# A change to a kernel

A Trainium2 kernel in Tile. Each change is traced through the code before it is run; then its result is given, and at the end why.

## The inputs

From the reference program:

~~~python
D_MODEL = 1024
BATCH = 1
SEQ = 256
DEPTH = 2
GRID_W = 64
CTX_LEN = 256
N_MIXERS = 3
RMS_EPS = 1e-6
ADA_CHUNKS = 6
D_RNN = D_MODEL
RG_BLOCK_W = 256
RG_BLOCKS = D_RNN // RG_BLOCK_W
CONV_WIDTH = 4
CONV_PAD = (2, 1)
LRU_C = 8.0
NA_HEAD_DIM = 64
NA_HEADS = D_MODEL // NA_HEAD_DIM
NA_ROWS_MAX = 8
NA_COLS = 16
FT_GROUPS = 4
FT_GROUP_W = D_MODEL // FT_GROUPS
D_FF = 7 * D_MODEL // 2
N_EXPERTS = 8
TOP_K = 2
kernel_name = "hybrid_rglru_natten_fnet_moe_dit"
_drawn_inputs = setup_inputs
def setup_inputs(seed: int = 0) -> dict:
    key = jax.random.key(seed)
    ks = jax.random.split(key, 32)
    (n_a, n_b, n_c), n_dense, n_moe = _layer_counts(DEPTH)
    d = D_MODEL
    def nrm(k, shape, s):
        return jax.random.normal(k, shape, jnp.float32) * s
    u = jax.random.uniform(ks[11], (n_a, 2, D_RNN), jnp.float32, 0.9, 0.999)
    a0 = u ** (1.0 / LRU_C)
    rg_lambda = jnp.log(a0) - jnp.log1p(-a0)
    return {
        "x": nrm(ks[0], (BATCH, SEQ, d), 1.0),
        "c": nrm(ks[1], (BATCH, d), 1.0),
        "ctx": nrm(ks[2], (BATCH, CTX_LEN, d), 1.0),
        "c_ctx": nrm(ks[3], (d,), 1.0),
        "ada_w": nrm(ks[4], (DEPTH, d, ADA_CHUNKS * d), 0.5 * d ** -0.5),
        "ada_b": nrm(ks[5], (DEPTH, ADA_CHUNKS * d), 0.02),
        "norm_g": 1.0 + nrm(ks[6], (DEPTH, 2, d), 0.1),
        "rg_w_in": nrm(ks[7], (n_a, d, 2 * D_RNN), d ** -0.5),
        "rg_conv_w": nrm(ks[8], (n_a, CONV_WIDTH, D_RNN), CONV_WIDTH ** -0.5),
        "rg_conv_b": nrm(ks[9], (n_a, D_RNN), 0.02),
        "rg_wa": nrm(ks[10], (n_a, 2, RG_BLOCKS, RG_BLOCK_W, RG_BLOCK_W), RG_BLOCK_W ** -0.5),
        "rg_ba": nrm(ks[12], (n_a, 2, D_RNN), 0.02),
        "rg_wi": nrm(ks[13], (n_a, 2, RG_BLOCKS, RG_BLOCK_W, RG_BLOCK_W), RG_BLOCK_W ** -0.5),
        "rg_bi": nrm(ks[14], (n_a, 2, D_RNN), 0.02),
        "rg_lambda": rg_lambda,
        "rg_w_out": nrm(ks[15], (n_a, D_RNN, d), D_RNN ** -0.5),
        "na_w_qkv": nrm(ks[16], (n_b, d, 3 * d), d ** -0.5),
        "na_q_g": 1.0 + nrm(ks[17], (n_b, NA_HEAD_DIM), 0.1),
        "na_k_g": 1.0 + nrm(ks[18], (n_b, NA_HEAD_DIM), 0.1),
        "na_rpb": nrm(ks[19], (n_b, NA_HEADS, 2 * NA_ROWS_MAX - 1, 2 * NA_COLS - 1), 0.1),
        "na_w_o": nrm(ks[20], (n_b, d, d), d ** -0.5),
        "ft_w_out": nrm(ks[21], (n_c, d, d), d ** -0.5),
        "ffn_w_gu": nrm(ks[22], (n_dense, d, 2 * D_FF), d ** -0.5),
        "ffn_w_down": nrm(ks[23], (n_dense, D_FF, d), D_FF ** -0.5),
        "moe_router": nrm(ks[24], (n_moe, d, N_EXPERTS), d ** -0.5),
        "moe_w_gu": nrm(ks[25], (n_moe, N_EXPERTS, d, 2 * D_FF), d ** -0.5),
        "moe_w_down": nrm(ks[26], (n_moe, N_EXPERTS, D_FF, d), D_FF ** -0.5),
    }
def setup_inputs(seed=0):
    import zlib
    import numpy as np
    out = dict(_drawn_inputs(seed))
    spreads = {}
    factors = {'rg_ba': 8.0, 'rg_bi': 8.0, 'na_q_g': 8.0, 'na_k_g': 8.0, 'na_rpb': 28.758}
    for name, (base, spread) in spreads.items():
        noise = np.random.default_rng([zlib.crc32(name.encode()), seed]).standard_normal(out[name].shape)
        drawn = base * np.exp(spread * noise) if base else spread * noise
        out[name] = jnp.asarray(drawn.astype(out[name].dtype))
    for name, factor in factors.items():
        out[name] = (out[name] * factor).astype(out[name].dtype)
    return out
~~~

## The kernel

This version passes the check below. Parts that the changes do not touch are left out, as marked.

~~~python
from contextlib import ExitStack
from functools import partial
import numpy as np
import concourse.bass as bass
import concourse.tile as tile
from concourse import bacc as _bacc
from concourse import mybir
from concourse.bass import ds
from concourse.bass_utils import run_bass_kernel_spmd
F32 = mybir.dt.float32
F32R = mybir.dt.float32r
I32 = mybir.dt.int32
AF = mybir.ActivationFunctionType
OP = mybir.AluOpType
AX = mybir.AxisListType
PSUM = bass.MemoryType.PSUM
P = 128
D = 1024
KT = D // P
T = 256
NT = 2 * T
FF = 3584
FT = FF // P
NE = 8
HEADS = 16
# ... lines 26 to 46 stand in the diff
            self.q.dma_start(r[:, :width], src)
            self.t[self.dma] = [r, None, None, pool]
            self.dma += 1
    def _split(self, n):
        self._dma()
        while self.spl < min(n, self.dma):
# ... lines 53 to 71 stand in the diff
        self.raw += self.whole
        self.whole = []
        self._split(i + self.split)
        assert self.spl > i
# ... lines 76 to 81 stand in the diff
        return r[:, :w]
def build(tc, a, out):
    nc = tc.nc
    with tc.tile_pool(name="k", bufs=1) as kp, tc.tile_pool(name="raw", bufs=4) as rawp, \
            tc.tile_pool(name="hi", bufs=2) as hip, tc.tile_pool(name="lo", bufs=2) as lop, \
            tc.tile_pool(name="sm", bufs=4) as sp, tc.tile_pool(name="xp", bufs=8) as xp, tc.tile_pool(name="ps", bufs=8, space=PSUM) as pp, ExitStack() as stack:
        up = stack.enter_context(tc.tile_pool(name="u", bufs=NU))
        def X(name, dt=F32):
            t = xp.tile([P, 512], dt, name=name, tag="x")
            return t
        def U(name, dt=F32):
            nonlocal up
            t = up.tile([P, 512], dt, name=name, tag="u")
            return t
        def PS(name):
            t = pp.tile([P, 512], F32, name=name, tag="p")
            return t
        def small(name, shape, dt=F32):
            t = sp.tile(shape, dt, name=name)
            return t
        act, tt, stt, ts = nc.scalar.activation, nc.vector.tensor_tensor, nc.vector.scalar_tensor_tensor, nc.vector.tensor_scalar
        mm = nc.tensor.matmul
        def mm3(ps, wl, wr, first, last):
            (lh, ll), (rh, rl) = wl, wr
            mm(ps, lhsT=lh, rhs=rh, start=first, stop=False)
# ... lines 107 to 113 stand in the diff
        cst = kp.tile([P, 4, P], F32, name="cst")
        ones, ident, tri, iota = (cst[:, i] for i in range(4))
        cT = kp.tile([P, KT, 2], F32, name="cT")
        cz = kp.tile([P, KT, 32], F32, name="cz")
        mod = kp.tile([P, 2, 6, KT, 2], F32, name="mod")
        A = kp.tile([P, 4, KT, 2], F32, name="A")
        rt = kp.tile([P, KT, NE], F32, name="rt")
        zp = [kp.tile([P, 2, T + 4], F32, name=f"zp{i}", tag=f"s{i}") for i in range(2)]
        qz = [kp.tile([P, 2, T], F32R, name=f"qz{i}", tag=f"s{i + 2}") for i in range(2)]
        def col(i, n=1):
            return cols[:, i:i + n]
# ... lines 125 to 144 stand in the diff
        for q in range(4):
            for i in range(7):
                order.append(("up", 7 * q + i))
                if i == 0 and q:
                    order.append(("down", q - 1))
        order.append(("down", 3))
        left = list(range(24))
# ... lines 152 to 160 stand in the diff
                for j in range(4):
# ... lines 162 to 168 stand in the diff
            add("wv", a["w_v"][i])
        for i in range(4):
            add("wo", a["w_o"][i])
# ... lines 172 to 175 left out
                if e or c:
                    for i in range(2):
                        add("mdown", a["m_down"][e if c else e - 1, 2 * ((c - 1) % 7) + i])
# ... lines 179 to 184 stand in the diff
            nc.sync.dma_start(t, a["xT"][:, k])
            x.append(t)
# ... lines 187 to 202 stand in the diff
                acc = small("acc", [P, 1])
                scr = U("scr")
                nc.vector.tensor_tensor_reduce(scr, raw[:, :512], scb[:, v, :512], 1.0, adab[:, l, c, f:f + 1],
                                               op0=OP.mult, op1=OP.add, accum_out=acc)
                scr = U("scr")
                nc.vector.tensor_tensor_reduce(scr, raw[:, 512:], scb[:, v, 512:], 1.0, acc,
                                               op0=OP.mult, op1=OP.add, accum_out=mod[:, l, c, f, v:v + 1])
        def set_A(n, f0, f1, vs=slice(0, 2)):
            l, i = divmod(n, 2)
            nv = vs.stop - vs.start
            g = cols[:, C_G + n * KT + f0:C_G + n * KT + f1].unsqueeze(2).to_broadcast([P, f1 - f0, nv])
            stt(A[:, n, f0:f1, vs], mod[:, l, 3 * i + 1, f0:f1, vs], 1.0, g, op0=OP.add, op1=OP.mult)
# ... lines 215 to 368 stand in the diff
                nc.gpsimd.tensor_tensor(i, i, z[f], op=OP.mult)
                t = U("th")
                c = d * KT + f
                act(t, e, AF.Tanh, scale=c4[:, c:c + 1])
                act(e, e, AF.Exp, scale=cm8[:, c:c + 1])
# ... lines 374 to 384 stand in the diff
                else:
# ... lines 386 to 407 stand in the diff
            ps = ada_ps[g]
            for k in range(4 * (n % 2), 4 * (n % 2) + 4):
                raw = W.get("ada0c")
                for j in range(4):
                    mm(ps[32 * j:32 * j + 32, :], lhsT=cz[:, k], rhs=raw[:, 512 * j:512 * j + 512], start=k == 0, stop=k == KT - 1,
                       tile_position=(0, 32 * j), skip_group_check=True)
            if n % 2 == 0:
                return
            s = U("adas")
            act(s, ps, AF.Copy)
            pm = PS("pm")
            for i in range(4):
                mm(pm[:, 8 * i:8 * i + 8], lhsT=s[:, P * i:P * i + P], rhs=col(C_SEL8, 8), start=True, stop=True)
            pv = pm[:, :32].rearrange("p (i c h v) -> p c h i v", i=4, c=2, h=2)
            for c in range(2):
# ... lines 423 to 478 stand in the diff
                ps = PS("po")
                for k in range(KT):
                    o = k * 256 + m * P
# ... lines 482 to 503 stand in the diff
                    w2 = W.get("up")
                    pg, pu = PS("pg"), PS("pu")
                    for ps, o in ((pg, 0), (pu, P)):
                        for k in range(KT):
                            mm3(ps, [w[:, k * 256 + o:k * 256 + o + P] for w in w2], hs[k], k == 0, k == KT - 1)
# ... lines 509 to 516 left out
                if ada_left and i >= 1:
                    raw = W.get("ada1")
# ... lines 519 to 521 left out
                    if c == 1 and f == 6:
                        set_A(2, 0, KT)
                    if c == 4 and f == 6:
                        set_A(3, 0, KT, slice(1, 2))
            else:
                if i == 3:
# ... lines 528 to 533 stand in the diff
                        ps = PS("pd")
                        for k in range(7):
                            o = k * 256 + m * P
                            mm3(ps, [w[:, o:o + P] for w in w2], hf[7 * i + k], k == 0, k == 6)
# ... lines 538 to 564 stand in the diff
                ps = PS("pk")
                for k in range(KT):
                    o = k * 256 + m * P
                    mm3(ps, [w[:, o:o + P] for w in w2], hs[k], k == 0, k == KT - 1)
                pk.append(ps)
        kraw, qraw, sqs = [], [], []
        pss = PS("ssk")
        for f in range(KT):
            t = X("kraw")
            act(t, pk[f], AF.Copy)
            sq = U("sq")
# ... lines 576 to 580 left out
        act(s, pss, AF.Sqrt, scale=1.0 / 64, bias=col(C_EPS))
        nc.vector.reciprocal(rk, s)
        psq = PS("ssq")
        for j in range(4):
            w2 = W.get("wq")
# ... lines 586 to 601 left out
        ts(qg8, col(C_QG), 0.125, None, op0=OP.mult)
# ... lines 603 to 611 left out
        ks, biases, scores, probs, pts, vs, os_ = {}, {}, {}, {}, {}, [[None] * 2 for _ in range(4)], {}
# ... lines 613 to 657 left out
        def turned(h):
            pr = probs.pop(h)
            pts[h] = []
            for j in range(2):
                ps = PS("ptt")
                for kk in range(2):
                    for qt in range(2):
                        o = kk * T + qt * P
                        nc.tensor.transpose(ps[:, o:o + P], pr[qt][0][:, (2 * j + kk) * P:(2 * j + kk + 1) * P], ident)
                pts[h].append(ps)
# ... lines 668 to 728 left out
        up = stack.enter_context(tc.tile_pool(name="m", bufs=NM))
        W.raw += [stack.enter_context(tc.tile_pool(name="raw2", bufs=NR))] * NR
        W.hi += [stack.enter_context(tc.tile_pool(name="hi2", bufs=2))] * 2
        W.lo += [stack.enter_context(tc.tile_pool(name="lo2", bufs=2))] * 2
        W.split, W.third = 4, 7
# ... lines 734 to 744 left out
        nrm = Norm(3, (1,))
        pl = [PS("pl") for _ in range(2)]
        def project(d, w2):
            ps = PS("po")
            for k in range(KT):
                o = k * 256 + (d % 2) * P
                mm3(ps[:, :T], [w[:, o:o + P] for w in w2], (os_[k][:, :T], os_[k][:, T:]), k == 0, k == KT - 1)
# ... lines 752 to 758 stand in the diff
            for q in range(2):
                mm(pl[q][:, :NE], lhsT=t[:, q * P:(q + 1) * P], rhs=rt[:, d], start=d == 0, stop=d == KT - 1)
                nc.tensor.transpose(ps[:, q * P:(q + 1) * P], t[:, q * P:(q + 1) * P], ident)
            for q in range(2):
                act(ht[q][d // 4][:, (d % 4) * P:(d % 4 + 1) * P], ps[:, q * P:(q + 1) * P], AF.Copy)
        rs = kp.tile([P, 4], F32, name="rs")
        xa = {}
        for d in range(KT):
            if d % 2 == 0:
                W.split = 4 if d < 6 else 3
                w2 = W.get("wo")
# ... lines 770 to 774 left out
        W.split = 4
# ... lines 776 to 781 left out
        gates = kp.tile([P, 2, NE], F32, name="gates")
# ... lines 783 to 786 left out
        wk = U("wk")[:, :2 * NE * NE].rearrange("p (q e o) -> p q e o", q=2, e=NE)
# ... lines 788 to 790 left out
        tt(wk2, lo_, le, op=OP.is_equal)
        tt(wk, lo_, le, op=OP.is_gt)
        tt(wk2, wk2, a_lt(cols, NE).unsqueeze(1).to_broadcast([P, 2, NE, NE]), op=OP.mult)
        tt(wk, wk, wk2, op=OP.add)
        nc.vector.tensor_reduce(rank, wk, axis=AX.X, op=OP.add)
        rank = rank.rearrange("p q e -> p (q e)")
        ts(sel, rank, 2.0, None, op0=OP.is_lt)
        ps = PS("pp")
# ... lines 799 to 802 left out
        ts(posf, rank, 2.0, BIG, op0=OP.is_ge, op1=OP.mult)
# ... lines 804 to 878 left out
        def down_chunk(weights, turned, py, c, back=None, y=None, between=None):
# ... lines 880 to 900 left out
        def gated(p, back, y):
            hi = U("yhi", F32R)
            lo = U("ylo", F32R)
            act(hi, p, AF.Copy, scale=back[1])
            stt(lo, p, back[1], hi.bitcast(F32), op0=OP.mult, op1=OP.subtract)
            y.append((hi, lo))
# ... lines 907 to 1027 left out
def add_expert(add, up, down, e):
# ... lines 1029 to 1032 left out
    for c in range(7):
        if c < 6:
            for i in range(4):
                add("mup", src(up, 4 * (c + 1) + i))
        for i in range(2):
            add("mdown", src(down, 2 * c + i))
# ... lines 1039 to 1045 stand in the diff
}
def _rows(w):
    k, n = w.shape
    return w.reshape(k // P, P, n).transpose(1, 0, 2)
def _pairs(w, step=256):
# ... lines 1051 to 1055 left out
def _kloc(rpb):
# ... lines 1057 to 1062 left out
    ri = np.where(inside, r[None] - r[:, None] + rmax - 1, 0)
# ... lines 1064 to 1066 left out
def _layout(x, c, ctx, c_ctx, ada_w, ada_b, norm_g, rg_w_in, rg_conv_w, rg_conv_b, rg_wa, rg_ba, rg_wi, rg_bi, rg_lambda,
            rg_w_out, na_w_qkv, na_q_g, na_k_g, na_rpb, na_w_o, ffn_w_gu, ffn_w_down, moe_router, moe_w_gu, moe_w_down):
    f = np.float32
    o = {}
    o["xT"] = np.concatenate([ctx[0], x[0]], 0).reshape(NT, KT, P).transpose(2, 1, 0)
# ... lines 1072 to 1087 stand in the diff
    o["router"] = _rows(moe_router[0])
    head = 2 * np.arange(KT)[None, :, None] + (np.arange(P) // 64)[:, None, None]
    sel = (head == np.arange(P)[None, None]).astype(f)
    o["selS"] = sel.reshape(P, 2, 512)
# ... lines 1092 to 1098 stand in the diff
    o["w_xz"] = wi[:, :768].reshape(4, 2, P, 768).transpose(0, 2, 1, 3).reshape(4, P, 1536)
    o["w_xzb"] = _pairs(wi[:, 768:1024])[0]
    o["w_gz"] = _pairs(wi[:, 1024:])
    g = np.stack([rg_wa[0], rg_wi[0]], 1)
    o["w_gate"] = g.reshape(2, 2, 4, 2, P, 256).transpose(2, 4, 0, 1, 3, 5).reshape(4, P, 2048)
    o["w_out"] = _pairs(rg_w_out[0])
    up = ffn_w_gu[0].reshape(KT, P, 2, FT, P)
# ... lines 1106 to 1134 left out
~~~

## The check

Each version is built for the chip and then run in the instruction-level simulator with its race detector on. The run must end, and the outputs must be finite and agree with the reference within bounds. A version can fail by a data race, a semaphore race, a deadlock, NaN or inf, wrong values, a read of memory that it has not written, or a refusal by the build. The simulator fills memory that was never written with NaN and refuses most reads of bytes that still belong to an earlier tile. Tile gives a tile its slot at its first write; tiles of one tag take their slots in the order in which the code first writes them, while other ready work may be reordered; a deadlock over slots is found when the kernel is built. The race detector takes semaphore waits and drains, with what follows from them, as order. Queue order serves between TensorE's matmuls and transposes, except in the row-tile case below; on another engine it does not order a compute instruction's write after an earlier compute instruction's read, whatever the distance. It also counts as data races, when nothing orders them, two engines on one PSUM bank and 32-partition quadrant, reads included; two matmuls from different row tiles of one tiling mode into one bank and quadrant; and two Pool instructions in which different Q7 cores both read or both write the same 16 partitions, the cores being counted from each operand's start partition. A wait on an engine's compute instruction covers its earlier compute instructions. Most reads of SBUF or PSUM bytes last written under another tensor's name are refused, padding included.

## Change 1, to the kernel above

~~~diff
--- before.py
+++ after.py
@@ -26,21 +26,32 @@
 EPS = 1e-6
 BIG = 4096.0
 C_ADAB, C_G, C_CW, C_CB, C_BA, C_BI, C_LAM, C_QG, C_KG, C_EPS = 0, 96, 128, 160, 168, 184, 200, 216, 217, 218
-C_SEL4, C_SEL8 = 219, 223
+C_SEL2, C_SEL8 = 219, 223
 C_LT = 231
 NCOL = C_LT + 64
 GENERAL = True
 MANUAL = True
 STEPS = [('operands', 4), ('score', 3), ('maxima', 3), ('exps', 2), ('turned', 1), ('values', 0), ('values_split', -1),
          ('normed', 2), ('turned_split', 1), ('scaled', 2)]
+STOP = False
+SPLIT_MODE = 'poolhi'
+MAN = False
+MIXER = "decay0 in0 conv0 conv1 zsplit0 gz0 conv2 conv3 conv4 conv5 conv6 conv7 zsplit1 ada0 gate0 gelu0 gz1 ada1 coef0 gelu1 scan0 zsplit2 gate1 gated0 gz2 coef1 gelu2 scan1 zsplit3 gate2 gated1 ada2 coef2 scan2 gate3 gated2 gz3 coef3 scan3 gelu3 gated3 ada3"
 NU, NM, NR, LEAD = 51, 8, 7, 3
+class Cut:
+    def __init__(self, parts):
+        self.parts = parts
+    def __getitem__(self, at):
+        o = at[1].start or 0
+        return self.parts[o // 512][:, o % 512:at[1].stop - o // 512 * 512]
 class Weights:
     def __init__(self, nc, raw, hi, lo, plan, q, split):
         self.nc, self.raw, self.hi, self.lo, self.plan, self.q, self.split = nc, list(raw), hi, lo, plan, q, split
         self.i = self.dma = self.spl = 0
         self.t, self.whole, self.third = {}, [], 0
+        self.end = len(plan)
     def _dma(self):
-        while self.raw and self.dma < len(self.plan):
+        while self.raw and self.dma < self.end:
             key, src, width, split = self.plan[self.dma]
             pool = self.raw.pop(0)
             r = pool.tile([P, 2048], F32, name="raw", tag="raw")
@@ -53,19 +64,34 @@
             key, src, width, split = self.plan[self.spl]
             if split:
                 t = self.t[self.spl]
+                if split == "cut":
+                    t[1], t[2] = (Cut([self.part("w", F32R) for _ in range(4)]) for _ in range(2))
+                    for j in range(0, 2048, 512):
+                        s = slice(j, j + 512)
+                        self.nc.scalar.activation(t[1][:, s], t[0][:, s], AF.Copy)
+                        self.nc.vector.tensor_tensor(t[2][:, s], t[0][:, s], t[1][:, s].bitcast(F32), op=OP.subtract)
+                    self.raw.append(t[3])
+                    self.spl += 1
+                    self._dma()
+                    continue
                 k = self.spl % len(self.hi)
                 hi = self.hi[k].tile([P, 2048], F32R, name="whi", tag="whi")
                 lo = self.lo[k].tile([P, 2048], F32R, name="wlo", tag="wlo")
-                if split == "pool":
+                if split == "poolhi":
                     self.nc.gpsimd.tensor_scalar(hi[:, :width], t[0][:, :width], 1.0, 0.0, op0=OP.mult, op1=OP.add)
                 else:
                     self.nc.scalar.activation(hi[:, :width], t[0][:, :width], AF.Copy)
-                eng = self.nc.gpsimd if self.third and self.spl % self.third == 0 else self.nc.vector
+                eng = self.nc.gpsimd if split == "pool" or self.third and self.spl % self.third == 0 else self.nc.vector
                 eng.tensor_tensor(lo[:, :width], t[0][:, :width], hi[:, :width].bitcast(F32), op=OP.subtract)
                 t[1], t[2] = hi, lo
                 self.raw.append(t[3])
             self.spl += 1
             self._dma()
+    def split_next(self):
+        n = self.spl
+        while not self.plan[n][3]:
+            n += 1
+        self._split(n + 1)
     def get(self, key):
         i = self.i
         assert self.plan[i][0] == key, (self.plan[i][0], key)
@@ -76,6 +102,8 @@
         self.i += 1
         r, hi, lo, pool = self.t.pop(i)
         w = self.plan[i][2]
+        if self.plan[i][3] == "cut":
+            return hi, lo
         if self.plan[i][3]:
             return hi[:, :w], lo[:, :w]
         self.whole = [pool]
@@ -107,7 +135,7 @@
             mm(ps, lhsT=lh, rhs=rl, start=False, stop=False)
             mm(ps, lhsT=ll, rhs=rh, start=False, stop=last)
         def pool_copy(out, x):
-            nc.gpsimd.tensor_scalar(out, x, 1.0, 0.0, op0=OP.mult, op1=OP.add)
+            return nc.gpsimd.tensor_scalar(out, x, 1.0, 0.0, op0=OP.mult, op1=OP.add)
         def split_lo(lo, x, hi):
             tt(lo, x, hi.bitcast(F32), op=OP.subtract)
         cols = kp.tile([P, NCOL], F32, name="cols")
@@ -125,20 +153,17 @@
         plan = []
         def add(key, src, width=2048, split=True):
             plan.append((key, src, width, split))
-        for half in range(2):
-            for i in range(4):
-                add(f"ada{half}", a["ada0"][half, i], split=False)
-            for i in (2 * half, 2 * half + 1):
-                add("xz", a["w_xz"][i], 1536)
-        add("xz", a["w_xzb"])
-        mixer_order = [("gz", 0), ("ada", 0), ("gate", 0), ("gz", 1), ("ada", 1), ("gate", 1), ("gz", 2), ("gate", 2), ("ada", 2),
-                       ("gate", 3), ("gz", 3), ("ada", 3)]
-        for what, n in mixer_order:
-            if what == "ada":
+        for q in range(4):
+            add("xz", a["w_xz"][q], 1536)
+        for step in MIXER.split():
+            what, n = step[:-1], int(step[-1])
+            if what == "in":
+                add("xz", a["w_xzb"])
+            elif what == "ada":
                 for i in range(4):
                     add("ada0c", a["ada0c"][n // 2, 4 * (n % 2) + i], split=False)
-            else:
-                add(what, a["w_" + what][n], split="pool")
+            elif what in ("gate", "gz"):
+                add(what, a["w_" + what][n], split=SPLIT_MODE)
         for i in range(4):
             add("wout", a["w_out"][i])
         order = []
@@ -152,9 +177,9 @@
         for what, i in order:
             if what == "up":
                 if i != 1:
-                    add("up", a["w_up"][i])
+                    add("up", a["w_up"][i], split=i or "cut")
                 if i == 0:
-                    add("up", a["w_up"][1])
+                    add("up", a["w_up"][1], split="pool")
                 if left and i >= 1:
                     add("ada1", a["ada1"][left.pop(0)], split=False)
             else:
@@ -162,7 +187,7 @@
                     add("down", a["w_down"][i, j], 1792)
         assert not left
         for i in range(4):
-            add("wk", a["w_k"][i])
+            add("wk", a["w_k"][i], split=("cut", "pool", True, True)[i])
         for i in range(4):
             add("wq", a["w_q"][i])
         for i in range(4):
@@ -179,6 +204,9 @@
         for i in range(2):
             add("mdown", a["m_down"][NE - 1, 12 + i])
         W = Weights(nc, [rawp] * 4, [hip] * 2, [lop] * 2, plan, nc.sync, 2)
+        W.part = U
+        started = ExitStack()
+        started.enter_context(tc.manual_schedule())
         x = []
         for k in range(KT):
             t = X("x")
@@ -187,16 +215,19 @@
         nc.gpsimd.dma_start(cT, a["cT"])
         nc.gpsimd.dma_start(cols, a["cols"])
         nc.gpsimd.dma_start(cst, a["cst"])
-        scb = kp.tile([P, 2, D], F32, name="scb", tag="scb")
-        nc.gpsimd.dma_start(scb, bass.AP(tensor=a["c2"].tensor, offset=a["c2"].offset, ap=[[0, P], [D, 2], [1, D]]))
-        nc.gpsimd.dma_start(rt, a["router"])
+        adas = {}
+        for q in range(4):
+            W.end = q + 1
+            if q == 0:
+                W._dma()
+            for i in ((0, 1), (2,), (3,), ())[q]:
+                adas[i] = [U("ada") for _ in range(KT)]
+                for k in range(KT):
+                    nc.sync.dma_start(adas[i][k], a["ada0"][i, k])
+            W._dma()
+        W.end = len(plan)
         nc.vector.memset(cz, 0.0)
-        for z in zp:
-            nc.vector.memset(z, 0.0)
-        for i in range(2):
-            nc.vector.memset(qz[i].bitcast(F32), 0.0)
         act(cz[:, :, 0:2], cT, AF.Silu)
-        act(scb, scb, AF.Silu)
         adab = col(C_ADAB, 96).rearrange("p (l c f) -> p l c f", l=2, c=6)
         def ada_dve(raw, l, c, f, vs):
             for v in vs:
@@ -215,154 +246,234 @@
         class Norm:
             def __init__(self, n, vs=(0, 1)):
                 self.n, self.l, self.i, self.vs = n, n // 2, n % 2, vs
-                self.blocks = [b for v in vs for b in (2 * v, 2 * v + 1)]
-            def add(self, k, xk):
-                sq = U("sq")
-                if isinstance(xk, tuple):
-                    for v in self.vs:
-                        act(sq[:, v * T:(v + 1) * T], xk[v], AF.Square)
+                self.r = self.s = self.sum = None
+                self.h = {}
+            def _cut(self, xk, vs):
+                if len(vs) == 2:
+                    return [(slice(0, NT), xk)]
+                v = vs[0]
+                return [(HALF[v], xk if xk.shape[-1] == T else xk[:, HALF[v]])]
+            def add(self, k, xk, vs=None):
+                vs = vs or self.vs
+                sq = self.sum if k == 0 and self.sum is not None else U("sq")
+                for h, xv in self._cut(xk, vs):
+                    act(sq[:, h], xv, AF.Square)
+                t = slice(vs[0] * T, (vs[-1] + 1) * T)
+                if k == 0:
+                    self.sum = sq
                 else:
-                    act(sq, xk, AF.Square)
-                self.sum = sq if k == 0 else self.sum
-                if k:
-                    t = slice(self.blocks[0] * P, (self.blocks[-1] + 1) * P)
                     tt(self.sum[:, t], self.sum[:, t], sq[:, t], op=OP.add)
-            def finish(self, s=None):
-                turn = s is None
-                if turn:
-                    s = small("std", [P, 4])
+            def finish(self, s=None, vs=None):
+                self.factors(s, vs)
+                if s is None:
+                    self.turned(vs)
+            def factors(self, s=None, vs=None):
+                vs = vs or self.vs
+                self.s = s = s if s is not None else self.s if self.s is not None else small("std", [P, 4])
                 ps = PS("ss")
-                for b in self.blocks:
-                    mm(ps[:, b:b + 1], lhsT=self.sum[:, b * P:(b + 1) * P], rhs=ones[:, 0:1], start=True, stop=True)
-                b = slice(self.blocks[0], self.blocks[-1] + 1)
+                b = slice(2 * vs[0], 2 * vs[-1] + 2)
+                for i in range(b.start, b.stop):
+                    mm(ps[:, i:i + 1], lhsT=self.sum[:, i * P:(i + 1) * P], rhs=ones[:, 0:1], start=True, stop=True)
                 act(s[:, b], ps[:, b], AF.Sqrt, scale=1.0 / D, bias=col(C_EPS))
                 nc.vector.reciprocal(s[:, b], s[:, b])
-                if not turn:
-                    return
-                self.r = PS("rstd")
-                for b in self.blocks:
-                    nc.tensor.transpose(self.r[:, b * P:(b + 1) * P], s[:, b:b + 1].to_broadcast([P, P]), ident)
-            def apply(self, k, xk):
-                xr = U("xr")
-                hi = U("hhi", F32R)
-                lo = U("hlo", F32R)
-                for v in self.vs:
-                    h = slice(v * T, (v + 1) * T)
+            def turned(self, vs=None):
+                vs = vs or self.vs
+                self.r = self.r if self.r is not None else PS("rstd")
+                for i in range(2 * vs[0], 2 * vs[-1] + 2):
+                    nc.tensor.transpose(self.r[:, i * P:(i + 1) * P], self.s[:, i:i + 1].to_broadcast([P, P]), ident)
+            def apply(self, k, xk, vs=None):
+                self.end(self.start(k, xk, vs))
+                return self.h[k]
+            def start(self, k, xk, vs=None):
+                if k not in self.h:
+                    self.h[k] = U("hhi", F32R), U("hlo", F32R)
+                hi, xr = self.h[k][0], U("xr")
+                vs = vs or self.vs
+                for v in vs:
+                    h = HALF[v]
                     xv = xk[v] if isinstance(xk, tuple) else xk[:, h]
-                    b = mod[:, self.l, 3 * self.i, k, v:v + 1]
                     stt(xr[:, h], xv, A[:, self.n, k, v:v + 1], self.r[:, h], op0=OP.mult, op1=OP.mult)
-                    act(hi[:, h], xr[:, h], AF.Identity, bias=b)
-                    stt(lo[:, h], xr[:, h], b, hi[:, h].bitcast(F32), op0=OP.add, op1=OP.subtract)
-                return hi, lo
+                    act(hi[:, h], xr[:, h], AF.Identity, bias=mod[:, self.l, 3 * self.i, k, v:v + 1])
+                return k, xr, vs
+            def end(self, started):
+                k, xr, vs = started
+                hi, lo = self.h[k]
+                for v in vs:
+                    h = HALF[v]
+                    stt(lo[:, h], xr[:, h], mod[:, self.l, 3 * self.i, k, v:v + 1], hi[:, h].bitcast(F32), op0=OP.add, op1=OP.subtract)
+        HALF = [slice(0, T), slice(T, NT)]
+        def boundary(w2, hk, nk, done, nrm, xs, key):
+            wn = []
+            def old(v, m, ks):
+                if ks[0] == 0:
+                    po[v, m] = PS("po")
+                for k in ks:
+                    o = k * 256 + m * P
+                    mm3(po[v, m][:, HALF[v]], [t[:, o:o + P] for t in w2], [t[:, HALF[v]] for t in hk[k]], k == 0, k == nk - 1)
+            def new(v, t, k):
+                for m in range(2):
+                    o = k * 256 + m * P
+                    mm3(pn[t][m][:, HALF[v]], [w[:, o:o + P] for w in wn[t]], [h[:, HALF[v]] for h in nrm.h[k]], k == 0, k == KT - 1)
+            po = {}
+            old(0, 0, range(nk))
+            old(0, 1, range(nk))
+            W._split(W.i + 2)
+            act(small("std", [P, 4])[:, 0:1], col(C_EPS), AF.Sqrt)
+            done(6, po.pop((0, 0)), 0)
+            done(7, po.pop((0, 1)), 0)
+            old(1, 0, range(nk))
+            nrm.factors(None, (0,))
+            old(1, 1, range(nk // 2))
+            nrm.turned((0,))
+            old(1, 1, range(nk // 2, nk))
+            W.split = 0
+            pn = [[PS("pn") for _ in range(2)] for _ in range(2)]
+            wn = [W.get(key), W.get(key)]
+            started = [nrm.start(k, xs[k], (0,)) for k in range(2)]
+            for v in range(2):
+                for k in range(KT):
+                    nrm.end(started.pop(0))
+                    for t in range(2):
+                        new(v, t, k)
+                    if k + 2 < KT:
+                        started.append(nrm.start(k + 2, xs[k + 2], (v,)))
+                    if v == 0:
+                        if k == 0:
+                            done(6, po.pop((1, 0)), 1)
+                        if k == 1:
+                            done(7, po.pop((1, 1)), 1)
+                        if k == 2:
+                            nrm.factors(None, (1,))
+                        if k == 4:
+                            nrm.turned((1,))
+                        if k >= 6:
+                            started.append(nrm.start(k - 6, xs[k - 6], (1,)))
+                    elif k == 3:
+                        W.split_next()
+            return pn
         LAT = slice(T, NT)
         nrm = Norm(0)
         for k in range(KT):
             nrm.add(k, x[k])
         nrm.finish()
-        def ada_first(key, f0):
+        behind = None
+        def ada_first(q):
             ps = PS("ada")
-            for i in range(4):
-                raw = W.get(key).rearrange("p (k c n) -> p k c n", k=2, c=2)
-                for kk in range(2):
-                    for c in range(2):
-                        j = 2 * c + kk
-                        mm(ps[32 * j:32 * j + 32, :], lhsT=cz[:, 2 * i + kk], rhs=raw[:, kk, c], start=i == 0, stop=i == 3,
-                           tile_position=(0, 32 * j), skip_group_check=True)
+            for k, w in enumerate(adas.pop(q)):
+                j = k % 4
+                mm(ps[32 * j:32 * j + 32, :], lhsT=cz[:, k], rhs=w, start=k < 4, stop=k > 3,
+                   tile_position=(0, 32 * j), skip_group_check=True)
+            nonlocal behind
             s = U("adas")
-            act(s, ps, AF.Copy)
+            behind = act(s, ps, AF.Copy)
+            return s
+        def ada_summed(q, s):
             pm = PS("pm")
             for f in range(4):
-                mm(pm[:, 4 * f:4 * f + 4], lhsT=s[:, P * f:P * f + P], rhs=col(C_SEL4, 4), start=True, stop=True)
-            pv = pm[:, :16].rearrange("p (f c v) -> p f c v", f=4, c=2)
-            for c in range(2):
-                tt(mod[:, 0, c, f0:f0 + 4], pv[:, :, c], adab[:, 0, c, f0:f0 + 4].unsqueeze(2).to_broadcast([P, 4, 2]), op=OP.add)
-            set_A(0, f0, f0 + 4)
-        h0 = {}
+                mm(pm[:, 2 * f:2 * f + 2], lhsT=s[:, P * f:P * f + P], rhs=col(C_SEL2, 2), start=True, stop=True)
+            m = mod[:, 0, 0:2, 2 * q:2 * q + 2]
+            tt(m, pm[:, :8].rearrange("p (c f v) -> p c f v", c=2, f=2),
+               adab[:, 0, 0:2, 2 * q:2 * q + 2].unsqueeze(3).to_broadcast([P, 2, 2, 2]), op=OP.add)
+            set_A(0, 2 * q, 2 * q + 2)
+        h0 = nrm.h
+        W.split = 1
+        wz = W.get("xz")
+        ada_summed(0, ada_first(0))
         pz = [PS("pz") for _ in range(6)]
-        for half in range(2):
-            ada_first(f"ada{half}", 4 * half)
-            for k2 in (2 * half, 2 * half + 1):
+        for q in range(4):
+            k = 2 * q
+            nrm.apply(k, x[k])
+            nrm.apply(k + 1, x[k + 1])
+            for f in range(6):
+                mm3(pz[f], [w[:, f * P:f * P + P] for w in wz], h0[k], q == 0, False)
+            if q < 3:
+                s = ada_first(q + 1)
+            for f in range(6):
+                if f == 2 and q < 3:
+                    ada_summed(q + 1, s)
+                mm3(pz[f], [w[:, 768 + f * P:768 + f * P + P] for w in wz], h0[k + 1], False, q == 3)
+            if q < 3:
                 wz = W.get("xz")
-                for kk in range(2):
-                    k = 2 * k2 + kk
-                    h0[k] = nrm.apply(k, x[k])
-                    for f in range(6):
-                        o = kk * 768 + f * P
-                        mm3(pz[f], [w[:, o:o + P] for w in wz], h0[k], k == 0, k == KT - 1)
-        wz = W.get("xz")
-        for f in range(2):
-            t = PS("pz")
-            for k in range(KT):
-                o = k * 256 + f * P
-                mm3(t, [w[:, o:o + P] for w in wz], h0[k], k == 0, k == KT - 1)
-            pz.append(t)
+        W.split = 2
         del x
-        lam = col(C_LAM, 16)
+        for z in zp:
+            nc.vector.memset(z, 0.0)
+        for i in range(2):
+            nc.vector.memset(qz[i].bitcast(F32), 0.0)
         c4 = kp.tile([P, 16], F32, name="c4")
         cm8 = kp.tile([P, 16], F32, name="cm8")
-        y0 = small("sp0", [P, 16])
-        y1 = small("sp1", [P, 16])
-        y2 = small("sp2", [P, 16])
-        act(y0, lam, AF.Abs)
-        act(y0, y0, AF.Exp, scale=-1.0)
-        ts(y1, y0, 2.0, None, op0=OP.add)
-        nc.vector.reciprocal(y1, y1)
-        tt(y0, y0, y1, op=OP.mult)
-        tt(y1, y0, y0, op=OP.mult)
-        ts(y2, y1, 1.0 / 17, None, op0=OP.mult)
-        for n in (15, 13, 11, 9, 7, 5, 3):
-            stt(y2, y2, 1.0 / n, y1, op0=OP.add, op1=OP.mult)
-        stt(y2, y2, 1.0, y0, op0=OP.add, op1=OP.mult)
-        ts(y1, lam, -1.0, 0.0, op0=OP.mult, op1=OP.max)
-        stt(y2, y2, 2.0, y1, op0=OP.mult, op1=OP.add)
-        ts(c4, y2, 4.0, None, op0=OP.mult)
-        ts(cm8, y2, -8.0, None, op0=OP.mult)
-        z, zs, gl, ys = {}, {}, {}, {}
-        def conv(f):
+        z, zs, gl, ys, wg, ri, ada_ps = {}, {}, {}, {}, {}, {}, {}
+        pooled = None
+        DM = [(d, m) for d in range(2) for m in range(2)]
+        def do_in(_):
+            wz = W.get("xz")
+            for f in range(2):
+                t = PS("pz")
+                for k in range(KT):
+                    o = k * 256 + f * P
+                    mm3(t, [w[:, o:o + P] for w in wz], h0[k], k == 0, k == KT - 1)
+                pz.append(t)
+        def do_decay(_):
+            lam = col(C_LAM, 16)
+            y0, y1, y2 = (small(f"sp{i}", [P, 16]) for i in range(3))
+            with tc.issue_after(behind.ins):
+                act(y0, lam, AF.Abs)
+            act(y0, y0, AF.Exp, scale=-1.0)
+            ts(y1, y0, 2.0, None, op0=OP.add)
+            nc.vector.reciprocal(y1, y1)
+            tt(y0, y0, y1, op=OP.mult)
+            tt(y1, y0, y0, op=OP.mult)
+            ts(y2, y1, 1.0 / 17, None, op0=OP.mult)
+            for n in (15, 13, 11, 9, 7, 5, 3):
+                stt(y2, y2, 1.0 / n, y1, op0=OP.add, op1=OP.mult)
+            stt(y2, y2, 1.0, y0, op0=OP.add, op1=OP.mult)
+            ts(y1, lam, -1.0, 0.0, op0=OP.mult, op1=OP.max)
+            stt(y2, y2, 2.0, y1, op0=OP.mult, op1=OP.add)
+            ts(c4, y2, 4.0, None, op0=OP.mult)
+            ts(cm8, y2, -8.0, None, op0=OP.mult)
+        def do_conv(f):
             b = zp[f % 2]
             act(b[:, :, 2:T + 2], pz[f].rearrange("p (s t) -> p s t", s=2), AF.Copy)
+            pz[f] = None
             t = X("z")
             tv = t.rearrange("p (s t) -> p s t", s=2)
-            ts(tv, b[:, :, 0:T], col(C_CW + f), col(C_CB + f), op0=OP.mult, op1=OP.add)
+            act(tv, b[:, :, 0:T], AF.Identity, bias=col(C_CB + f), scale=col(C_CW + f))
             for j in range(1, 4):
                 stt(tv, b[:, :, j:j + T], col(C_CW + j * KT + f), tv, op0=OP.mult, op1=OP.add)
             z[f] = t
-        def zsplit(n):
+        def do_zsplit(n):
             for f in (2 * n, 2 * n + 1):
                 hi = U("zhi", F32R)
                 lo = U("zlo", F32R)
                 pool_copy(hi, z[f])
                 split_lo(lo, z[f], hi)
                 zs[f] = hi, lo
-        def gz(n):
+        def do_gz(n):
             wz = W.get("gz")
             for m in range(2):
                 ps = PS("pgz")
                 for k in range(KT):
                     o = k * 256 + m * P
                     mm3(ps, [w[:, o:o + P] for w in wz], h0[k], k == 0, k == KT - 1)
+                gl[2 * n + m] = ps
+        def do_gelu(n):
+            for f in (2 * n, 2 * n + 1):
                 t = U("gl")
-                gl[2 * n + m] = ps, t
-        def gelu(n):
-            for m in range(2):
-                ps, t = gl[2 * n + m]
-                act(t, ps, AF.Gelu_apprx_tanh)
-                gl[2 * n + m] = t
-        ri, th = {}, {}
-        DM = [(d, m) for d in range(2) for m in range(2)]
-        def gates(n, part):
-            if part == 0:
-                wg[n] = [w.rearrange("p (d g k m) -> p d g k m", d=2, g=2, k=2) for w in W.get("gate")]
-            for d, m in DM[:3] if part == 0 else DM[3:]:
+                act(t, gl[f], AF.Gelu_apprx_tanh)
+                gl[f] = t
+        def do_gate(n):
+            wg = [w.rearrange("p (d g k m) -> p d g k m", d=2, g=2, k=2) for w in W.get("gate")]
+            for d, m in DM:
                 f = 2 * n + m
                 for g in range(2):
                     ps = PS("pg")
                     for k in range(2):
-                        mm3(ps, [w[:, d, g, k, m * P:(m + 1) * P] for w in wg[n]], zs[2 * n + k], k == 0, k == 1)
+                        mm3(ps, [w[:, d, g, k, m * P:(m + 1) * P] for w in wg], zs[2 * n + k], k == 0, k == 1)
                     t = U("ri")
                     act(t, ps, AF.Sigmoid, bias=col((C_BI if g else C_BA) + d * KT + f))
                     ri[n, d, m, g] = t
-        def coefs(n):
+            del zs[2 * n], zs[2 * n + 1]
+        def do_coef(n):
             for d, m in DM:
                 f = 2 * n + m
                 e, i = ri[n, d, m, 0], ri[n, d, m, 1]
@@ -374,11 +485,13 @@
                 stt(t, e, 1.0, t, op0=OP.add, op1=OP.mult)
                 stt(e, t, 2.0, t, op0=OP.subtract, op1=OP.mult)
                 nc.gpsimd.tensor_scalar(t, t, -1.0, 1.0, op0=OP.mult, op1=OP.add)
-                th[n, d, m] = t
-        def scans(n):
+                ri[n, d, m, 2] = t
+        def do_scan(n):
             for d, m in DM:
-                e, i, t = ri[n, d, m, 0], ri[n, d, m, 1], th.pop((n, d, m))
+                e = ri[n, d, m, 0]
                 act(e, e, AF.Sqrt, scale=-1.0)
+            for d, m in DM:
+                e, i, t = (ri[n, d, m, j] for j in range(3))
                 tt(i, i, e, op=OP.mult)
                 if d == 0:
                     nc.vector.tensor_tensor_scan(e, t, i, 0.0, op0=OP.mult, op1=OP.add)
@@ -386,22 +499,21 @@
                     a0, a1 = slice(T - 1, None, -1), slice(NT - 1, T - 1, -1)
                     nc.vector.tensor_tensor_scan(e[:, a0], t[:, a0], i[:, a0], 0.0, op0=OP.mult, op1=OP.add)
                     nc.vector.tensor_tensor_scan(e[:, a1], t[:, a1], i[:, a1], e[:, 0:1], op0=OP.mult, op1=OP.add)
-        def gated(n):
+                del ri[n, d, m, 1], ri[n, d, m, 2]
+        def do_gated(n):
+            nonlocal pooled
             for m in range(2):
                 f = 2 * n + m
-                y = ri[n, 0, m, 0]
-                tt(y, y, ri[n, 1, m, 0], op=OP.add)
+                y = ri.pop((n, 0, m, 0))
+                tt(y, y, ri.pop((n, 1, m, 0)), op=OP.add)
                 tt(y, y, gl.pop(f), op=OP.mult)
                 hi = U("yhi", F32R)
                 lo = U("ylo", F32R)
-                pool_copy(hi, y)
+                pooled = pool_copy(hi, y)
                 split_lo(lo, y, hi)
                 ys[f] = hi, lo
-                del z[f], zs[f]
-            for key in [k for k in ri if k[0] == n]:
-                del ri[key]
-        ada_ps = {}
-        def ada_rest(n):
+                del z[f]
+        def do_ada(n):
             g = n // 2
             if n % 2 == 0:
                 ada_ps[g] = PS("ada")
@@ -423,56 +535,36 @@
                 for h in range(2):
                     tt(mod[:, 0, 2 + 2 * g + c, 4 * h:4 * h + 4], pv[:, c, h],
                        adab[:, 0, 2 + 2 * g + c, 4 * h:4 * h + 4].unsqueeze(2).to_broadcast([P, 4, 2]), op=OP.add)
-        wg = {}
-        conv(0)
-        conv(1)
-        zsplit(0)
-        gz(0)
-        for f in range(2, KT):
-            conv(f)
-        del pz
-        zsplit(1)
-        ada_rest(0)
-        gates(0, 0)
-        gates(0, 1)
-        gelu(0)
-        for n in range(4):
-            if n < 2:
-                gz(n + 1)
-            if n == 0:
-                ada_rest(1)
-            if n == 2:
-                ada_rest(2)
-            if n == 3:
-                gz(3)
-            coefs(n)
-            if n < 2:
-                gelu(n + 1)
-            scans(n)
-            if n < 2:
-                zsplit(n + 2)
-            if n < 3:
-                gates(n + 1, 0)
-            else:
-                gelu(3)
-            gated(n)
-            if n < 3:
-                gates(n + 1, 1)
-            else:
-                ada_rest(3)
+        if not MAN:
+            started.close()
+        mixer = {"in": do_in, "decay": do_decay, "conv": do_conv, "zsplit": do_zsplit, "gz": do_gz, "gelu": do_gelu, "gate": do_gate,
+                 "coef": do_coef, "scan": do_scan, "gated": do_gated, "ada": do_ada}
+        for step in MIXER.split():
+            mixer[step[:-1]](int(step[-1]))
+        started.close()
         set_A(1, 0, KT)
-        del h0, z, zs, gl, ri, th, wg
-        def residual(xk, ps, l, c, k):
-            for v in range(2):
+        del h0, z, zs, gl, ri, wg, pz
+        if STOP:
+            return
+        def residual(xk, ps, l, c, k, vs=(0, 1)):
+            for v in vs:
                 h = slice(v * T, (v + 1) * T)
                 stt(xk[:, h], ps[:, h], mod[:, l, c, k, v:v + 1], xk[:, h], op0=OP.mult, op1=OP.add)
         x = []
-        for k in range(KT):
-            t = X("x")
-            nc.gpsimd.dma_start(t, a["xT"][:, k])
-            x.append(t)
+        with tc.issue_after(pooled.ins):
+            for k in range(KT):
+                t = X("x")
+                nc.gpsimd.dma_start(t, a["xT"][:, k])
+                x.append(t)
+        scb = kp.tile([P, 2, D], F32, name="scb", tag="scb")
+        with tc.issue_after(pooled.ins):
+            nc.gpsimd.dma_start(scb, bass.AP(tensor=a["c2"].tensor, offset=a["c2"].offset, ap=[[0, P], [D, 2], [1, D]]))
+            nc.gpsimd.dma_start(rt, a["router"])
+        turning = ExitStack()
+        turning.enter_context(tc.manual_schedule())
         nrm = Norm(1)
-        for j in range(4):
+        for j in range(3):
+            W.split = 3 if j == 2 else 2
             wo = W.get("wout")
             for m in range(2):
                 d = 2 * j + m
@@ -482,22 +574,25 @@
                     mm3(ps, [w[:, o:o + P] for w in wo], ys[k], k == 0, k == KT - 1)
                 residual(x[d], ps, 0, 2, d)
                 nrm.add(d, x[d])
+        def wout_done(d, ps, v):
+            residual(x[d], ps, 0, 2, d, (v,))
+            nrm.add(d, x[d], (v,))
+        W.split = 1
+        pp2 = boundary(W.get("wout"), ys, KT, wout_done, nrm, x, "up")
+        hs = [nrm.h[k] for k in range(KT)]
+        turning.close()
+        W.split = 2
         del ys
-        nrm.finish()
-        hs, hf = [], {}
+        hf = {}
+        act(scb, scb, AF.Silu)
         ada_left = [(c, f) for c in range(6) for f in range(0, KT, 2)]
         xl = None
+        def down_done(d, ps, v):
+            h = HALF[v]
+            stt(xl[:, d] if v else x[d][:, h], ps[:, h], mod[:, 0, 5, d, v:v + 1], x[d][:, h], op0=OP.mult, op1=OP.add)
+            nrm.add(d, xl[:, d] if v else x[d][:, h], (v,))
         for what, i in order:
             if what == "up":
-                if i == 0:
-                    wt = [W.get("up"), W.get("up")]
-                    pp2 = [(PS("pg"), PS("pu")) for _ in range(2)]
-                    for k in range(KT):
-                        hs.append(nrm.apply(k, x[k]))
-                        for w2, pgu in zip(wt, pp2):
-                            for g in range(2):
-                                o = k * 256 + g * P
-                                mm3(pgu[g], [w[:, o:o + P] for w in w2], hs[k], k == 0, k == KT - 1)
                 if i < 2:
                     pg, pu = pp2[i]
                 else:
@@ -528,6 +623,9 @@
                     nrm = Norm(2)
                     xl = kp.tile([P, KT, T], F32, name="xl", tag="scb")
                 for j in range(4):
+                    if i == 3 and j == 3:
+                        break
+                    W.split = 3 if i == 3 and j == 2 else 2
                     w2 = W.get("down")
                     for m in range(2):
                         d = 2 * j + m
@@ -538,27 +636,26 @@
                         if i < 3:
                             residual(x[d], ps, 0, 5, d)
                         else:
-                            m5 = mod[:, 0, 5, d]
-                            stt(x[d][:, :T], ps[:, :T], m5[:, 0:1], x[d][:, :T], op0=OP.mult, op1=OP.add)
-                            stt(xl[:, d], ps[:, T:], m5[:, 1:2], x[d][:, T:], op0=OP.mult, op1=OP.add)
-                            nrm.add(d, (x[d][:, :T], xl[:, d]))
-                for k in range(7):
-                    del hf[7 * i + k]
+                            for v in range(2):
+                                down_done(d, ps, v)
+                if i < 3:
+                    for k in range(7):
+                        del hf[7 * i + k]
         del hs
-        nrm.finish()
+        turning = ExitStack()
+        turning.enter_context(tc.manual_schedule())
+        W.split = 1
+        pk = boundary(W.get("down"), [hf[21 + k] for k in range(7)], 7, down_done, nrm,
+                      [(x[k][:, :T], xl[:, k]) for k in range(KT)], "wk")
+        pk = pk[0] + pk[1]
+        hs = [nrm.h[k] for k in range(KT)]
+        turning.close()
+        W.split = 2
+        del x, hf
         selS, selB = [U("selS") for _ in range(2)], [U("selB") for _ in range(2)]
         for i in range(2):
             nc.gpsimd.dma_start(selS[i], a["selS"][:, i])
             nc.gpsimd.dma_start(selB[i], a["selB"][:, i])
-        hs, pk = [], []
-        wt = [W.get("wk"), W.get("wk")]
-        pk = [PS("pk") for _ in range(4)]
-        for k in range(KT):
-            hs.append(nrm.apply(k, (x[k][:, :T], xl[:, k])))
-            for j in range(4):
-                o = k * 256 + (j % 2) * P
-                mm3(pk[j], [w[:, o:o + P] for w in wt[j // 2]], hs[k], k == 0, k == KT - 1)
-        del x
         for j in (2, 3):
             w2 = W.get("wk")
             for m in range(2):
@@ -752,7 +849,7 @@
             stt(xl[:, d], ps[:, :T], mod[:, 1, 2, d, 1:2], xl[:, d], op0=OP.mult, op1=OP.add)
             t = U("xa")
             ts(t[:, :T], xl[:, d], A[:, 3, d, 1:2], None, op0=OP.mult)
-            nrm.add(d, (None, xl[:, d]))
+            nrm.add(d, xl[:, d])
             return t
         def turn_tokens(d, t):
             ps = PS("pht")
@@ -1039,7 +1136,7 @@
 SHAPES = {
     "xT": (P, KT, NT), "cT": (P, KT, 2), "c2": (2, D), "cols": (P, NCOL), "cst": (P, 4, P), "router": (P, KT, NE),
     "selS": (P, 2, 512), "selB": (P, 2, 512), "bias": (HEADS, P, 2 * T),
-    "ada0": (2, 4, P, 2048), "ada0c": (2, 8, P, 2048), "ada1": (24, P, 2048),
+    "ada0": (4, KT, P, 512), "ada0c": (2, 8, P, 2048), "ada1": (24, P, 2048),
     "w_xz": (4, P, 1536), "w_xzb": (P, 2048), "w_gate": (4, P, 2048), "w_gz": (4, P, 2048), "w_out": (4, P, 2048),
     "w_up": (FT, P, 2048), "w_down": (4, 4, P, 1792), "w_k": (4, P, 2048), "w_q": (4, P, 2048), "w_v": (4, P, 2048),
     "w_o": (4, P, 2048), "m_up": (NE, 28, P, 2048), "m_down": (NE, 14, P, 2048),
@@ -1072,16 +1169,16 @@
     c2 = np.stack([c_ctx, c[0]])
     o["c2"] = c2
     o["cT"] = c2.reshape(2, KT, P).transpose(2, 1, 0)
-    sel4, sel8 = np.zeros((P, 4), f), np.zeros((P, 8), f)
+    sel2, sel8 = np.zeros((P, 4), f), np.zeros((P, 8), f)
     for j in range(4):
         for v in range(2):
-            sel4[32 * j + v, 2 * (j // 2) + v] = 1
+            sel2[32 * j + v, v] = 1
             sel8[32 * j + v, 2 * j + v] = 1
     lt = np.tile(np.tril(np.ones((NE, NE), f), -1).reshape(1, -1), (P, 1))
     o["cols"] = np.concatenate([
         _cols(ada_b), _cols(norm_g.reshape(4, D)), _cols(rg_conv_w[0]), _cols(rg_conv_b), _cols(rg_ba[0]), _cols(rg_bi[0]),
         _cols(rg_lambda[0]), np.tile(na_q_g[0], 2)[:, None], np.tile(na_k_g[0], 2)[:, None], np.full((P, 1), EPS, f),
-        sel4, sel8, lt], 1)
+        sel2, sel8, lt], 1)
     i = np.arange(P)
     o["cst"] = np.stack([np.ones((P, P), f), np.eye(P, dtype=f), (i[:, None] < i[None]).astype(f),
                          np.tile(i.astype(f), (P, 1))], 1)
@@ -1092,7 +1189,7 @@
     o["selB"] = sel.transpose(2, 1, 0).reshape(P, 2, 512)
     o["bias"] = _kloc(na_rpb[0])
     w0 = ada_w[0].reshape(D, 6, D)
-    o["ada0"] = w0[:, :2].reshape(4, 2, P, 2, 2, 512).transpose(4, 0, 2, 1, 3, 5).reshape(2, 4, P, 2048)
+    o["ada0"] = w0[:, :2].reshape(KT, P, 2, 4, 256).transpose(3, 0, 1, 2, 4).reshape(4, KT, P, 512)
     o["ada0c"] = w0[:, 2:].reshape(KT, P, 2, 2048).transpose(2, 0, 1, 3)
     o["ada1"] = ada_w[1].reshape(D, 24, 2, P).transpose(1, 3, 2, 0).reshape(24, P, 2048)
     wi = rg_w_in[0]
~~~

### Trace

1. Hunks in the diff's order.
 - Constants: `C_SEL2` replaces `C_SEL4`; `MIXER` is a step string.
 - `Cut` is a view over four U tiles. `Weights` gains `end`, the split kinds "cut" and "poolhi", a new meaning for "pool", and `split_next`; `get` returns the pair of Cuts.
 - `pool_copy` returns its instruction. The plan becomes four xz, then the MIXER order. up0 and wk0 are "cut", up1 and wk1 "pool".
 - Start: manual schedule, 32 `ada` tiles in tag u, `W.end` stepping. The scb and router DMAs and the zp and qz memsets move later.
 - `Norm` is split into factors, turned, start and end, by halves. `boundary` is new.
 - `ada_first` works by quarters. The mixer becomes step functions.
 - wout 3 and the last down chunk go through `boundary`, which also does up0/up1 and wk0/wk1. `add` takes `xl[:, d]`; the host layouts of `ada0` and `sel2` change.

2. Plan against consumption. Execution takes xz at q=0..3, then walks the same `MIXER.split()`. in0 takes `w_xzb`, each gz or gate takes one entry, and each ada takes four through `range(4 * (n % 2), ...)`. Steps without weights add none. conv0 to conv7, zsplit0 to zsplit3 and gate, gz, gelu, coef, scan, gated and ada 0 to 3 all occur. zsplit3 follows conv7, and gelu3 follows gz3. The keys agree.

3. Start DMAs. At q=0, `W.end`=1 loads xz0, then ada 0 and 1 load (16 tiles). q=1 loads ada 2 and xz1, q=2 loads ada 3 and xz2, q=3 loads xz3. Four raws are then in use. `W.get("xz")` with split 1 splits index 0, returns its raw and loads index 4 under the restored end. Tag u holds 32 ada plus the sum and 7 squares, 40 of 51. Later, 24 ada, growing h pairs and xr stay below 51, because each quarter frees eight ada tiles while adding four h tiles.

4. Is the quarter layout right? `reshape(KT, P, 2, 4, 256).transpose(3, 0, 1, 2, 4)` gives q, k, p, c, 256, so column block f of 128 is 2c + f2. `ada_first` puts k into row group j = k % 4, with start for k<4 and stop for k>3. All 128 output partitions are written by four 32-column cz slices. These are column tiles in separate quadrants, and the Trainium skill's PSUM page makes start clear bits per bank and quadrant, so k=1 does not clear k=0's bits.
 `sel2[32 * j + v, v] = 1` sums the groups, and pm columns are (c, f, v), as rearranged. The host array keeps four columns, so C_SEL8=223 still holds. The matching shapes are [P,2,2,2].

5. PSUM at the start: rstd, six pz and one ada make 8. `ada_summed(q + 1, s)` writes pm only after the ada bank was copied to `s`, so pm finds a slot. At in0, rstd was last read by apply of k=7, so pz reaches exactly 8. conv0 and conv1 free two before gz0. Accumulation: k=0 starts with `q == 0`, and the second k of q=3 stops. The groups lie in separate banks.

6. Tag u through the mixer, counted in first-write order: h0 16, zsplit0/1 24, gate0 32 then 28, gelu0 30, coef0 34, gelu1 36, scan0 28, zsplit2 32, gate1 40 then 36, gated0 34, coef1 38, gelu2 40, scan1 32, zsplit3 36, gate2 44 then 40, gated1 38, coef2 42, scan2 34, gate3 42. The peak is 44 of 51. No first write depends on a release later in the code.

7. Are zp's edges still zero at conv? The memsets precede the mixer, and the convolution writes only `2:T + 2`. The first tap on ScalarE is Identity with [P,1] scale and bias, legal and equal to w*x+b. `ri` keys: coef stores index 2, scan deletes 1 and 2, gated pops 0. `del z[f]` comes after coef read z.

8. Reload: x, scb and rt DMAs are held behind `pooled.ins`, the f=7 Pool copy. x takes slots of z, whose last readers are earlier in the code. scb is read first by `act(scb, scb, AF.Silu)`, after its DMA, and rt much later. xl takes the scb slot at down 3, after the 24 ada1 entries, which end at up 24.

9. Boundary weights. At wout 2, split 3 covers wout 3 and up0. up0 goes into eight u tiles, so hip holds only wout2 and wout3. `W._split(W.i + 2)` then splits up1 into wout2's slot; wout3, still read by the v=1 halves, keeps its own.
 With split 0, `get` needs spl > i, which holds for up0 and up1. `split_next` skips the unsplit ada1 and splits up2 into wout3's slot, whose last read is before. For wk: down 2 covers down 3 and wk0; wk1 and then wk2 follow likewise.
 Cut indexing: o=896 gives part 1, columns 384 to 512; o=1920 gives part 3, 384 to 512. Writes at j give 0 to 512.

10. Boundary PSUM. po(0,0) and po(0,1) are evacuated before po(1,0). Then come ss, po(1,1) and rstd. At the first `new`, po(1,0), po(1,1), rstd and four pn make 7. At k=2 both po are done, so the second ss makes 6. No slot cycle appears, even with each engine held to code order.

11. Does v=1's start in pn damage v=0? v=0 runs k=0 to 7 to its stop first. v=1, k=0 then clears the bits of the bank, not its data, and writes the other 256 columns. Both halves are written before pg and pu are read whole. In po each v has its own bank and only its half is read.

12. The `started` list: starts 0 and 1, each trip appends k+2, and trips 6 and 7 append v=1's 0 and 1. v=1 then appends 2 to 7, and the last pop is 7. Data: factors for v=0 come after `done(6)` and `done(7)` of v=0. v=1's done calls are at k=0 and 1, factors at 2, turned at 4 and the first start at 6. Row-tile order is sound.
 The transposes at k=4 enter the rstd bank that VectorE reads for v=0, the sharpest PSUM pairing. It is one tile, and Tile's bank tracking serialises two engines on one bank of a tensor.

13. Sum tile by halves: at k=0, v=0 allocates it and v=1 finds `self.sum is not None`. `_cut` takes T-wide inputs whole and slices 512-wide ones. For Norm(3, (1,)) `xl[:, d]` lands in HALF[1], matching b = 2 to 4. The dummy Sqrt writes a `std` tile that nobody reads, in a tag with four slots.
 tag u at the first boundary: ys 16, cut 8, sum and squares, h 16, three xr, under 51. At the second, hf is 14 in place of 16.

14. Returned order: `pp2[i]` unpacks to the m=0 and m=1 banks, pg and pu. `pk[0] + pk[1]` is j=0,1 then 2,3, as the heads need. The last down loop breaks at j=3, and boundary takes that entry with seven hf pairs, o+P at most 1792. Left-out lines that might use `Norm.blocks` cannot be checked.

15. Weighing: no fault was found in plan order, slots, banks or values. The riskiest new access is the half-wise rstd rewrite beside VectorE reads, closed by `nrm.turned((1,))` at k == 4 on the same tile, ahead of the first v=1 start at k >= 6. The remainder of doubt is the unseen lines and the manual scheduling. The forecast is a pass.

Verdict before the run: it passes the check (chance of passing: 82 in 100).

### Result

The version passed the check.

## Why change 1 passed

A near version read memory that it had not written, or went out of bounds:

~~~text
RuntimeError: Attempt to read data for sbuf tensor sq_4962 (id: 755) accessed memory that's potentially conflicting with
  - flo_4202 (line 122, 
~~~

From that version to this one:

~~~diff
--- before.py
+++ after.py
@@ -247,6 +247,6 @@
             def __init__(self, n, vs=(0, 1)):
                 self.n, self.l, self.i, self.vs = n, n // 2, n % 2, vs
-                self.r = self.s = None
-                self.sum, self.h = {}, {}
+                self.r = self.s = self.sum = None
+                self.h = {}
             def _cut(self, xk, vs):
                 if len(vs) == 2:
@@ -256,5 +256,5 @@
             def add(self, k, xk, vs=None):
                 vs = vs or self.vs
-                sq = U("sq")
+                sq = self.sum if k == 0 and self.sum is not None else U("sq")
                 for h, xv in self._cut(xk, vs):
                     act(sq[:, h], xv, AF.Square)
~~~

The place most easily broken is the square sum when a norm is fed by halves. `down_done` runs `for v in range(2)` per `d`, so Norm(2) gets `add(0, ...)` twice, once per half. The first call allocates `sq` and writes columns 0 to 256; the second must write 256 to 512 of the same tile. `sq = self.sum if k == 0 and self.sum is not None else U("sq")` does that, with `self.sum = None` at the start.

The near version took `U("sq")` each time. Since `self.sum = sq` follows at k = 0, the second half's fresh tile replaced the first, holding only columns 256 to 512. The next add, k = 1 with v = 0, then reads `self.sum[:, t]` over columns 0 to 256, which nobody wrote under that name. Its message says so: a read of `sq_4962` over bytes last held by `flo_4202`. That this is the k = 1, v = 0 read is likely; the message does not name the call.

The rule is the check's own: most reads of SBUF or PSUM bytes last written under another tensor's name are refused. Norm(0) and Norm(1) call `add` at k = 0 with both halves, and `wout_done` only reaches d = 6 and 7, so only the last down chunk exposes it.

The trace in hindsight. No step that bears on the verdict is found false; step 4 misnames one thing, since `tile_position=(0, 32 * j)` puts k into column group j, not row group j, as its next lines on column tiles imply. Step 13 decides it: "v=1 finds `self.sum is not None`" is the line that separates this version from the near one. Step 15 ranked the `rstd` rewrite as the riskiest access instead, so the weighing missed the more fragile place, though step 13 had closed it. The recounts hold: peak 44 of 51 in tag u through the mixer, 8 PSUM banks at the start, 7 at the first `new` and 6 at the second `ss`, `o+P` at most 1792. Step 14 left open whether unseen lines use `Norm.blocks`; the pass settles that for the simulator. The serialising of `rstd` in step 12 rests on Tile's bank tracking, and the run raised no race there; behaviour on a chip is not run.

To carry over. When an accumulator that was filled by one whole-width call is split into calls per half, check that the first-trip branch of the second half reuses the first half's tile, and trace the next add's read over both halves.
